# A change to a kernel

A Trainium2 kernel in Tile for eight cores. Each change is traced through the code before it is run; then its result is given, and at the end why.

## The inputs

From the reference program:

~~~python
D_MODEL = 1024
BATCH = 1
SEQ = 256
DEPTH = 2
HEAD_DIM = 64
EPS = 1e-6
WIN_Q_HEADS = 6
WIN_KV_HEADS = 2
WIN_GROUP = WIN_Q_HEADS // WIN_KV_HEADS
WINDOW = 128
WIN_BLOCK = WINDOW
DIFF_HEADS = 4
DIFF_QK_DIM = HEAD_DIM // 2
DIFF_V_DIM = HEAD_DIM
Q_BLOCK = 128
DN_HEADS = 6
DN_DK = HEAD_DIM
DN_DV = HEAD_DIM
DN_CHUNK = 64
CONV_W = 5
WIN_WIDTH = WIN_Q_HEADS * HEAD_DIM
DIFF_WIDTH = DIFF_HEADS * DIFF_V_DIM
DN_WIDTH = DN_HEADS * DN_DV
MIX_WIDTH = WIN_WIDTH + DIFF_WIDTH + DN_WIDTH
IN_SPLITS = (
    WIN_Q_HEADS * HEAD_DIM,
    WIN_KV_HEADS * HEAD_DIM,
    WIN_KV_HEADS * HEAD_DIM,
    DIFF_HEADS * 2 * DIFF_QK_DIM,
    DIFF_HEADS * 2 * DIFF_QK_DIM,
    DIFF_HEADS * DIFF_V_DIM,
    DN_HEADS * (2 * DN_DK + DN_DV),
    DN_HEADS * DN_DV,
    2 * DN_HEADS,
    2 * DN_HEADS,
)
MIX_IN = sum(IN_SPLITS)
D_FF = 2752
kernel_name = 'hybrid_parallel_head_encoder'
~~~

The reference program's inputs, by name, type and shape, before any split over the cores:

~~~text
x: bfloat16 [1, 256, 1024]
ln_ffn1: bfloat16 [2, 1024]
ffn1_w_in: bfloat16 [2, 1024, 5504]
ffn1_w_out: bfloat16 [2, 2752, 1024]
ln_mix: bfloat16 [2, 1024]
w_mix_in: bfloat16 [2, 1024, 2968]
conv_w: bfloat16 [2, 5, 1152]
sink_logits: bfloat16 [2, 6]
diff_lambda: bfloat16 [2, 4, 32]
diff_norm_g: bfloat16 [2, 64]
dn_A_log: bfloat16 [2, 2, 6]
dn_dt_bias: bfloat16 [2, 2, 6]
dn_norm_g: bfloat16 [2, 64]
w_mix_out: bfloat16 [2, 1024, 1024]
ln_ffn2: bfloat16 [2, 1024]
ffn2_w_in: bfloat16 [2, 1024, 5504]
ffn2_w_out: bfloat16 [2, 2752, 1024]
ln_final: bfloat16 [1024]
~~~

## The kernel

This version passes the check below. Parts that the changes do not touch are left out, as marked.

~~~python
import math
import numpy as np
import concourse.bass as bass
from concourse import dve_ops, mybir
ALU = mybir.AluOpType
AF = mybir.ActivationFunctionType
AX = mybir.AxisListType
BF = mybir.dt.bfloat16
F32 = mybir.dt.float32
F16 = mybir.dt.float16
G = [list(range(8))]
EIGHT = ("core_a", "core_b", "hbm")
NEG = -1.0e30
EPS = 1e-6
HC = (115, 115, 114)
def input_shard_spec():
    return {
        "ffn1_w_out": (None, None, EIGHT),
        "ffn2_w_out": (None, None, EIGHT),
        "w_mix_in": (None, EIGHT, None),
        "w_mix_out": (None, None, EIGHT),
    }
# ... lines 23 to 41 left out
def kernel(tc, ins, outs):
    nc = tc.nc
    V, S, PE, P, SY = nc.vector, nc.scalar, nc.tensor, nc.gpsimd, nc.sync
# ... lines 45 to 47 left out
    def table(name, arr):
        arr = arr.reshape(arr.shape[0], -1)
        tabs[name] = nc.inline_tensor(np.ascontiguousarray(arr), name=name)
        return tabs[name]
# ... lines 52 to 57 left out
    NOSYNC = mybir.DependencyInfo(mybir.DependencyClass.Sync, mybir.DependencyReason.DATA)
    with (
        tc.sbuf_pool(name="cst", bufs=1) as cst,
        tc.sbuf_pool(name="wts", bufs=1) as wts,
        tc.sbuf_pool(name="rcv", bufs=1) as rcv,
        tc.sbuf_pool(name="wk", bufs=2) as wk,
        tc.sbuf_pool(name="w1", bufs=1) as w1p,
        tc.psum_pool(name="ps", bufs=8) as psp,
    ):
        idf = cst.tile([128, 128], F32, name="idf")
        S.dma_start(out=idf[:], in_=t_id[:, :])
        tri = cst.tile([128, 2, 128], BF, name="tri")
        S.dma_start(out=tri[:].rearrange("p a b -> p (a b)"), in_=t_tri[:, :])
        gr = cst.tile([13, 128], BF, name="gr")
        S.dma_start(out=gr[0:8], in_=ins["ln_ffn1"][0, :].rearrange("(c p) -> c p", p=128))
        S.preload_act_table_set("natural_log_exp_and_others")
        pid = SY.snap(SY.partition_id())
        hd = SY.snap(pid % 6)
        dh = SY.snap(pid // 2)
        zw = cst.tile([128, 512], BF, name="zw")
        V.memset(zw[:], 0.0)
        def warm(n, dep=None, w=512):
            wb_ = psp.tile([128, 512], F32, name="bank")
            for _ in range(n):
                i = PE.matmul(wb_[:, 0:w], lhsT=zw[:, 0:128], rhs=zw[:, 0:w], start=True, stop=True)
                if dep is not None:
                    tc.add_manual_dep(i.ins, dep.ins.name, NOSYNC, reason="order")
        def order(i, dep):
            tc.add_manual_dep(i.ins, dep.ins.name, NOSYNC, reason="order")
            return i
        def bank():
            return psp.tile([128, 512], F32, name="bank")
        pid_a = P.snap(P.partition_id())
        hd_a = P.snap(pid_a % 6)
        def cload(name, tab, shape, dt=BF, dep=None, pool=cst, eng=SY):
            t = pool.tile(shape, dt, name=name)
            flat = t[:] if len(shape) == 2 else t[:].rearrange(
                {3: "p a b -> p (a b)", 4: "p a b c -> p (a b c)", 5: "p a b c d -> p (a b c d)"}[len(shape)])
            i = eng.dma_start(out=flat, in_=tab[:, :])
            if dep is not None:
                tc.add_manual_dep(i.ins, dep.ins.name, NOSYNC, reason="pace")
            return t
        def load_rows():
            cr = cst.tile([10, 192], BF, name="cr")
            P.dma_start(out=cr[:].rearrange("a (s c) -> a s c", s=3),
                         in_=ins["conv_w"][:].rearrange("l t (s c) -> (l t) s c", s=3)[:, :, bass.ds(hd_a * 64, 64)])
            sr = cst.tile([1, 266], BF, name="sr")
# ... lines 105 to 108 left out
            nr = cst.tile([4, 64], BF, name="nr")
# ... lines 110 to 116 left out
        xt = [w1p.tile([128, 1024], BF, name=f"zm{h}") for h in range(2)]
        for h in range(2):
            SY.dma_start(out=xt[h][:], in_=x[0, h * 128 : (h + 1) * 128, :])
        cr, nr, sr = load_rows()
        wi, wo = {}, {}
        def load_wi(name, l, dep=None):
            t = wts.tile([128, 8, 688], BF, name=f"wi_{name}")
            w = ins[f"{name}_w_in"]
            for k in range(2):
                for c in range(0, 8, 2):
                    i = SY.dma_start(
                        out=t[:, c : c + 2, k * 344 : (k + 1) * 344],
                        in_=w[l, c * 128 : (c + 2) * 128, bass.ds(pid * 344 + k * 2752, 344)].rearrange(
# ... lines 130 to 132 left out
                    if dep is not None:
                        tc.add_manual_dep(i.ins, dep.ins.name, NOSYNC, reason="pace")
            wi[name, l] = t
        def load_wo(name, l, dep=None):
            t = wts.tile([115, 8, 3, 128], BF, name=f"wo_{name}")
            w = ins[f"{name}_w_out"][l].rearrange("(r h) f -> r h f", r=8)
            ii = []
            ii.append(SY.dma_start(out=t[:, :, 0:2, :].rearrange("p r c f -> p r (c f)"),
                                   in_=w[:, 0:230, :].rearrange("r (p c) f -> p r (c f)", c=2)))
            ii.append(SY.dma_start(out=t[0:114, :, 2, :], in_=w[:, 230:344, :].rearrange("r p f -> p r f")))
            if dep is not None:
                for i in ii:
                    tc.add_manual_dep(i.ins, dep.ins.name, NOSYNC, reason="pace")
            wo[name, l] = t
# ... lines 147 to 149 left out
        def load_wm(l, dep=None):
            t = w1p.tile([128, 2968], BF, name="wmraw")
            for a, b in ((1408, 2968), (0, 1408)):
                i = SY.dma_start(out=t[:, a:b], in_=ins["w_mix_in"][l][:, a:b])
                if dep is not None:
                    tc.add_manual_dep(i.ins, dep.ins.name, NOSYNC, reason="pace")
            wmraw[l] = t
        def pack_wm(l, part, engs):
            src = wmraw[l]
            if l not in wpk:
                wpk[l] = (w1p.tile([128, 8, 132], BF, name="wpka"), w1p.tile([128, 8, 512], BF, name="wpkb"))
            pk = wpk[l][part]
            n = [0]
            def cp(o, i):
                e = engs[n[0] % len(engs)]
                n[0] += 1
                (e.copy if e is S else e.tensor_copy)(o, i)
            def six(off, base):
                cp(pk[:, 0:6, off : off + 64], src[:, base : base + 384].rearrange("p (r c) -> p r c", c=64))
                cp(pk[:, 6:8, off : off + 64], src[:, base : base + 128].rearrange("p (r c) -> p r c", c=64))
            def kv(off, base):
                for a, b, s in ((0, 3, 0), (3, 6, 1), (6, 8, 0)):
                    cp(pk[:, a:b, off : off + 64],
                       src[:, base + 64 * s : base + 64 * s + 64].unsqueeze(1).broadcast_to([128, b - a, 64]))
            def pair(off, base):
                cp(pk[:, :, off : off + 64].rearrange("p (a b) c -> p a b c", b=2),
                   src[:, base : base + 256].rearrange("p (a c) -> p a c", c=64).unsqueeze(2).broadcast_to([128, 4, 2, 64]))
            if part == 0:
                six(0, 1408)
                six(64, 1792)
                for a, b in ((0, 6), (6, 8)):
                    (P if engs[0] is P else V).tensor_scalar(out=pk[:, a:b, 128:130], in0=src[:, 2944:2956].rearrange("p (j r) -> p r j", j=2)[:, 0 : b - a],
                                    scalar1=-1.0, scalar2=None, op0=ALU.mult)
                    cp(pk[:, a:b, 130:132], src[:, 2956:2968].rearrange("p (j r) -> p r j", j=2)[:, 0 : b - a])
            else:
                six(0, 2176)
                six(64, 2560)
# ... lines 187 to 192 left out
        def send_wm(l, part):
            send((wma if part == 0 else wmb)[l][:], wpk[l][part][:], rearrange="R p S f -> S p R f")
        wmo = {}
        def load_wmo(l, dep=None):
            a = wts.tile([128, 6, 128], BF, name=f"wmoa{l}")
            b = wts.tile([64, 4, 128], BF, name=f"wmob{l}")
            w = ins["w_mix_out"][l]
            ii = [
                SY.dma_start(out=a[0:64], in_=w[0:384].rearrange("(r p) f -> p r f", p=64)),
                SY.dma_start(out=a[64:128], in_=w[640:1024].rearrange("(r p) f -> p r f", p=64)),
                SY.dma_start(out=b[:], in_=w[384:640].rearrange("(r p) f -> p r f", p=64)),
            ]
            if dep is not None:
                for i in ii:
                    tc.add_manual_dep(i.ins, dep.ins.name, NOSYNC, reason="pace")
# ... lines 208 to 211 left out
        xo = cst.tile([128, 2, 128], BF, name="xo")
        SY.dma_start(out=xo[:], in_=x[0, :, bass.ds(pid * 128, 128)].rearrange("(h p) d -> p h d", p=128))
        def paced(dep, **kw):
            i = SY.dma_start(**kw)
            if dep is not None:
                tc.add_manual_dep(i.ins, dep.ins.name, NOSYNC, reason="pace")
        gcol = {}
        gall = cst.tile([128, 13], F32, name="gall")
        ghalf = cst.tile([128, 13], F32, name="ghalf")
        gfin = cst.tile([128, 128], BF, name="gfin")
        prm = {}
        def lam_init(l):
            return 0.8 - 0.6 * math.exp(-0.3 * l)
        def load_prm():
# ... lines 226 to 230 left out
            pall = cst.tile([128, 330], F32, name="pall")
# ... lines 232 to 234 left out
            sm = cst.tile([128, 2, 14], F32, name="sm")
            V.memset(sm[:, :, 10:12], 0.0)
            V.tensor_copy(sm[:, :, 12:14], pall[:, 68:72].rearrange("p (l j) -> p l j", l=2))
            S.activation(sm[:, :, 1:3], pall[:, 64:68].rearrange("p (l j) -> p l j", l=2), AF.Exp)
            dl = pall[:, 74:330].rearrange("p (a b) -> p a b", b=32)
            pr = cst.tile([128, 4, 32], F32, name="pr")
            V.tensor_tensor(out=pr[:], in0=dl[:, 0::2, :], in1=dl[:, 1::2, :], op=ALU.mult)
            V.reduce_sum(sm[:, :, 8:10], pr[:].rearrange("p (l m) b -> p l m b", l=2), axis=AX.X)
            for l in range(2):
                dq = cst.tile([128, 5, 128], BF, name=f"dgq{l}")
                dv = cst.tile([64, 5, 64], BF, name=f"dgv{l}")
                for t in range(5):
                    sc = pall[:, 5 * l + t : 5 * l + t + 1]
                    if l == 0:
                        S.activation(dq[:, t, :], idb[:], AF.Copy, scale=sc)
                    else:
                        P.tensor_scalar(out=dq[:, t, :], in0=idb[:], scalar1=sc, scalar2=None, op0=ALU.mult)
                for t in range(5):
                    sc = pall[0:64, 16 + 5 * l + t : 17 + 5 * l + t]
                    if l == 0:
                        S.activation(dv[:, t, :], idb[0:64, 0:64], AF.Copy, scale=sc)
                    else:
                        P.tensor_scalar(out=dv[:, t, :], in0=idb[0:64, 0:64], scalar1=sc, scalar2=None, op0=ALU.mult)
                prm[l] = dict(dq=dq, dv=dv, sm=sm[:, l])
# ... lines 259 to 263 left out
            V.tensor_scalar(out=sm[:, :, 1:3], in0=sm[:, :, 1:3], scalar1=-1.0, scalar2=None, op0=ALU.mult)
            S.activation(sm[:, :, 8:10], sm[:, :, 8:10], AF.Exp)
            V.tensor_tensor(out=sm[:, :, 7:8], in0=sm[:, :, 9:10], in1=sm[:, :, 8:9], op=ALU.subtract)
            for l in range(2):
                V.tensor_scalar(out=sm[:, l, 7:8], in0=sm[:, l, 7:8], scalar1=-lam_init(l), scalar2=None, op0=ALU.add)
        idb = cst.tile([128, 128], BF, name="idb")
        V.tensor_copy(idb[:], idf[:])
        idh = cst.tile([128, 128], F16, name="idh")
        x0id = cst.tile([128, 1, 2, 128], F16, name="x0id")
        ura = cst.tile([128, 2, 3, 128], BF, name="ura")
        urb = cst.tile([128, 2, 2, 128], BF, name="urb")
        mk = cst.tile([128, 2, 3, 128], BF, name="mk")
        bo = cst.tile([128, 128], BF, name="bo")
        def late_consts():
# ... lines 278 to 283 left out
            for b in range(2):
                V.tensor_copy(urb[:, :, b, :], tri[:])
                V.tensor_scalar(out=mk[:, :, 2 * b, :], in0=tri[:], scalar1=-1.0, scalar2=-NEG, op0=ALU.add, op1=ALU.mult)
            V.memset(bo[:], 0.0)
            V.memset(bo[0:64, 0:64], 1.0)
            V.memset(bo[64:128, 64:128], 1.0)
        onef = cst.tile([128, 128], F32, name="onef")
        V.memset(onef[:], 1.0)
        oneb = cst.tile([128, 128], BF, name="oneb")
        V.memset(oneb[:], 1.0)
        epsc = cst.tile([128, 1], F32, name="epsc")
        V.memset(epsc[:], EPS)
        qkb = cst.tile([128, 1], F32, name="qkb")
        V.memset(qkb[0:64, :], math.log(0.125))
        V.memset(qkb[64:128, :], 0.0)
        biast = cst.tile([128, 772], F32, name="biast")
        per = biast[:, 768:770]
        ra, rx, rs, ro, rd, rxt = {}, {}, {}, {}, {}, {}
        rf = {}
        bufs = []
        for h in range(2):
            t = rcv.tile([115, 8, 3, 128], BF, name=f"ra{h}")
            bufs += [t[:]]
            for l in range(2):
                for n in ("ffn1", "ffn2"):
                    ra[n, l, h] = t
        for l in range(2):
            for ni, n in enumerate(("mix", "ffn2", "nxt")):
                for h in range(2):
                    if n == "nxt" and l == 1:
                        rx[n, l, h] = rcv.tile([128, 8, 128], BF, name=f"rx_{n}{l}{h}")
                        rf[h] = rcv.tile([128, 8, 1], F32, name=f"rf{h}")
                        bufs += [rx[n, l, h][:], rf[h][:]]
                        continue
                    par = (3 * l + ni) % 2
                    if (par, h) not in rxt:
                        rxt[par, h] = rcv.tile([128, 8, 128], BF, name=f"rx{par}{h}")
                        bufs += [rxt[par, h][:]]
                    rx[n, l, h] = rxt[par, h]
                    rs[n, l, h] = rcv.tile([8, 128], BF, name=f"rs_{n}{l}{h}")
                    bufs += [rs[n, l, h][:]]
            for h in range(2):
                ro[l, h] = rcv.tile([128, 8, 128], BF, name=f"ro{l}{h}")
                bufs += [ro[l, h][:]]
            rd[l] = rcv.tile([64, 8, 128], BF, name=f"rd{l}")
            wma[l] = rcv.tile([128, 8, 132], BF, name=f"wma{l}")
            wmb[l] = rcv.tile([128, 8, 512], BF, name=f"wmb{l}")
            bufs += [rd[l][:], wma[l][:], wmb[l][:]]
        nsem = 62
        with tc.collective(replica_groups=G, shared_outs=bufs, sems=nsem) as cc:
            sem_i = [0]
            def send(dst, src, repeat=None, rearrange=None):
                s = cc.sems[sem_i[0]]
                sem_i[0] += 1
                kw = dict(repeat=repeat) if repeat else dict(rearrange=rearrange)
                inc = cc.remote_dma_broadcast_einops(dst, src, remote_sem=s, **kw)
                cc.wait_inc(s, inc, acquire=[dst])
# ... lines 341 to 344 left out
            g0 = cst.tile([128, 8], F32, name="g0")
            V.tensor_copy(g0[:], b[:, 0:8])
            rstd0 = []
            for h in range(2):
# ... lines 349 to 355 left out
                junk = w1p.tile([128, 1024], BF, name="sw")
                ssc = cst.tile([128, 1], F32, name=f"ssc{h}")
                S.activation(junk[:], xt[h][:], AF.Square, accum_out=ssc[:])
                dg = cst.tile([128, 128], F32, name=f"dg{h}")
# ... lines 360 to 362 left out
                r = wk.tile([128, 128], F32, name="rstd")
                S.activation(r[:], b[:, 0:128], AF.Ln, scale=1.0 / 1024, bias=epsc[:])
                S.activation(r[:], r[:], AF.Exp, scale=-0.5)
                rstd0.append(r)
            warm(3)
            xres = [cst.tile([128, 128], F32, name=f"xres{h}") for h in range(2)]
            gx = [cst.tile([128, 128], F32, name=f"gx{h}") for h in range(2)]
            def own_slices():
# ... lines 371 to 373 left out
                V.tensor_scalar(out=ghalf[:], in0=gall[:], scalar1=0.5, scalar2=None, op0=ALU.mult)
                for key, j in ((("ffn1", 1), 8), (("mix", 0), 9), (("mix", 1), 10), (("ffn2", 0), 11), (("ffn2", 1), 12)):
                    gcol[key] = (gall[:, j : j + 1], ghalf[:, j : j + 1])
                b = bank()
                for h in range(2):
                    PE.matmul(b[:, h * 128 : (h + 1) * 128], lhsT=xo[:, h, :], rhs=idb[:], start=True, stop=True)
                for h in range(2):
                    V.tensor_copy(xres[h][:], b[:, h * 128 : (h + 1) * 128])
                    scale_gx(h, ("mix", 0))
            rs_i = [None]
            def rstd_row(key, dep):
                b = bank()
                order(PE.matmul(b[:, 0:128], lhsT=oneb[0:8, :], rhs=rs[key][:], start=True, stop=True), dep)
                r = wk.tile([128, 128], F32, name="rstd")
                S.activation(r[:], b[:, 0:128], AF.Ln, scale=1.0 / 1024, bias=epsc[:])
                rs_i[0] = S.activation(r[:], r[:], AF.Exp, scale=-0.5)
                return r
            def silu(dst, src, shape, tag, dep=None, mul=V):
                p_, f_ = shape
                c = wk.tile([128, f_], F32, name=f"sc{tag}")
                e = wk.tile([128, f_], F32, name=f"se{tag}")
                i = V.tensor_scalar(out=c[0:p_, :], in0=src, scalar1=-80.0, scalar2=None, op0=ALU.max)
                if dep is not None:
                    order(i, dep)
                S.activation(e[0:p_, :], c[0:p_, :], AF.Exp, scale=-1.0)
                S.activation(e[0:p_, :], e[0:p_, :], AF.Ln, bias=1.0)
                j = S.activation(e[0:p_, :], e[0:p_, :], AF.Exp, scale=-1.0)
                mul.tensor_tensor(out=dst, in0=c[0:p_, :], in1=e[0:p_, :], op=ALU.mult)
                return i, j
            def publish(h, b_ap, factor, key, gk):
                V.scalar_tensor_tensor(out=xres[h][:], in0=b_ap, scalar=float(factor), in1=xres[h][:], op0=ALU.mult, op1=ALU.add)
                xg = wk.tile([128, 128], BF, name="xg")
                V.scalar_tensor_tensor(out=xg[:], in0=b_ap, scalar=gcol[gk][1 if factor == 0.5 else 0],
                                       in1=gx[h][:], op0=ALU.mult, op1=ALU.add)
                send(rx[key + (h,)][:], xg[:], repeat="R p t -> S p R t")
                sq = wk.tile([128, 128], BF, name="sq")
                V.tensor_tensor(out=sq[:], in0=xres[h][:], in1=xres[h][:], op=ALU.mult)
                def fin(dep=None):
                    b2 = bank()
                    i = PE.matmul(b2[0:1, 0:128], lhsT=oneb[:, 0:1], rhs=sq[:], start=True, stop=True)
                    if dep is not None:
                        order(i, dep)
                    ssm[0] = i
                    s1 = wk.tile([1, 128], BF, name="s1")
                    S.copy(s1[:], b2[0:1, 0:128])
                    send(rs[key + (h,)][:], s1[:], repeat="R p t -> S (R p) t")
                pend.append(fin)
            pend, ssm = [], [None]
            def flush(dep=None):
                while pend:
                    pend.pop(0)(dep)
            def scale_gx(h, gk):
                S.activation(gx[h][:], xres[h][:], AF.Copy, scale=gcol[gk][0])
            def ffn(name, l, rhs, rstds, kin, key, gk, last=False, gnext=None, mid=None):
                w = wi[name, l]
                first = None
                rstds = rstds or {}
                r1, late_ = [], None
                for h in range(2):
                    act = wk.tile([115, 3, 128], BF, name="act")
                    for grp in ((0,), (1,), (2,)):
                        n = len(grp)
                        m = HC[grp[0]]
                        b = bank()
                        bv = b[:].rearrange("p (c g t) -> p c g t", c=2, g=2)
                        for ci, c in enumerate(grp):
                            for gu in range(2):
                                base, step = gu * 344 + (c if c < 2 else 230), 2 if c < 2 else 1
                                for k in range(8):
                                    i = PE.matmul(bv[0:m, ci, gu, :], lhsT=w[:, k, base : base + step * (m - 1) + 1 : step],
                                                  rhs=rhs[h][:, k, :], start=(k == 0), stop=(k == 7))
                                    first = first or i
                                if kin is not None and h == 0:
                                    if (c, gu) == (0, 0):
                                        rstds[0] = rstd_row(kin + (0,), i)
                                    if (c, gu) == ((1, 0) if kin[0] == "ffn2" else (2, 0)):
                                        rstds[1] = rstd_row(kin + (1,), i)
                                        r1 = [rs_i[0]]
                        flush(i)
                        g = wk.tile([115, 128], F32, name="fg", bufs=3)
                        i1 = V.custom_op(dve_ops.TENSOR_MUL_SAT, out=g[0:m], in0=b[0:m, 0:128], in1=rstds[h][0:m], s0=3.0e38, s1=-80.0)
                        e = wk.tile([115, 128], F32, name="fe", bufs=3)
                        j = S.activation(e[0:m], g[0:m], AF.Exp, scale=-1.0)
                        if r1 and r1[0] is not None:
                            order(j, r1[0])
                            r1 = [None]
                        if late_ is not None:
                            late_(i1)
                        S.activation(e[0:m], e[0:m], AF.Ln, bias=1.0)
                        S.activation(e[0:m], e[0:m], AF.Exp, scale=-1.0)
                        u = wk.tile([115, 128], F32, name="fu", bufs=3)
                        V.tensor_tensor(out=u[0:m], in0=b[0:m, 128:256], in1=rstds[h][0:m], op=ALU.mult)
                        V.tensor_tensor(out=u[0:m], in0=u[0:m], in1=g[0:m], op=ALU.mult)
                        def late_(dep, act=act, u=u, e=e, m=m, c=grp[0], h=h):
                            i2 = V.tensor_tensor(out=act[0:m, c, :], in0=u[0:m], in1=e[0:m], op=ALU.mult)
                            if dep is not None:
                                order(i2, dep)
                            send(ra[name, l, h][0:m, :, c : c + 1, :], act[0:m, c : c + 1, :], repeat="R p c t -> S p R c t")
                late_(None)
                if mid is not None:
                    mid(i)
                wt = wo[name, l]
                ob_ = [bank(), bank()]
                def outmm(h, cs):
                    for c in cs:
                        for r in range(8):
                            a, ww = ra[name, l, h][0 : HC[c], r, c, :], wt[0 : HC[c], r, c, :]
                            o = PE.matmul(ob_[h][:, 0:128], lhsT=a if last else ww, rhs=ww if last else a,
                                          start=(c == 0 and r == 0), stop=(c == 2 and r == 7))
                    return o
                outmm(0, (0, 1, 2))
                warm(2, outmm(1, (0, 1)), 256)
                for h in range(2):
# ... lines 487 to 489 left out
                    if last:
                        xn = wk.tile([128, 128], F32, name="xn")
                        V.scalar_tensor_tensor(out=xn[:], in0=b[:, 0:128], scalar=0.5, in1=xresT[h][:], op0=ALU.mult, op1=ALU.add)
                        fs = wk.tile([128, 128], BF, name="fs")
                        V.tensor_tensor(out=fs[:], in0=xn[:], in1=gfin[:], op=ALU.mult)
                        send(rx[key + (h,)][:], fs[:], repeat="R p t -> S p R t")
                        sqj = wk.tile([128, 128], BF, name="sq")
                        fss_ = wk.tile([128, 1], F32, name="fsp")
                        S.activation(sqj[:], xn[:], AF.Square, accum_out=fss_[:])
                        send(rf[h][:], fss_[:], repeat="R p t -> S p R t")
                    else:
                        publish(h, b[:, 0:128], 0.5, key, gk)
                        if h == 0:
                            flush()
                        if gnext is not None:
                            scale_gx(h, gnext)
                return first
            def mixer(l, key, gk, gnext, on_conv):
                sm, dgq, dgv = prm[l]["sm"], prm[l]["dq"], prm[l]["dv"]
                wa_, w = wma[l], wmb[l]
                kin = ("mix", l)
                st = {}
                def proj(o, wt, h, lo, dep=None):
                    for k in range(8):
                        i = PE.matmul(o, lhsT=wt[:, k, lo : lo + 128], rhs=rx[kin + (h,)][:, k, :], start=(k == 0), stop=(k == 7))
                        if dep is not None and k == 0:
                            order(i, dep)
                    return i
                def headnorm(src, n, tag):
                    sq = w1p.tile([64, n], BF, name=f"hsq{tag}")
                    i = S.activation(sq[:], src, AF.Square)
                    b = bank()
                    PE.matmul(b[0:64, 0:n], lhsT=oneb[0:64, 0:64], rhs=sq[:], start=True, stop=True)
                    r = w1p.tile([64, n], F32, name=f"hr{tag}")
                    S.activation(r[:], b[0:64, 0:n], AF.Ln, scale=1.0 / 64, bias=epsc[0:64])
                    S.activation(r[:], r[:], AF.Exp, scale=-0.5)
                    return r, i
                rst = w1p.tile([128, 2, 132], F32, name="rstm")
                rr = rst[:, :, 0:128]
                owin = w1p.tile([64, 2, 128], BF, name="owin")
                odn = w1p.tile([128, 2, 128], BF, name="odn")
                bt = w1p.tile([128, 2, 2, 2], F32, name="bt")
                def halves(ap):
                    return ap.rearrange("p (a b) -> p a b", a=2)
                def main():
                    xq = w1p.tile([128, 260], BF, name="xq")
                    V.memset(xq[:, 0:2], 0.0)
                    V.memset(xq[:, 258:260], 0.0)
                    t4 = w1p.tile([128, 2, 4], F32, name="t4")
# ... lines 539 to 563 left out
                    n4 = w1p.tile([128, 2, 4], F32, name="n4")
# ... lines 565 to 567 left out
                    sp = w1p.tile([128, 2, 4], F32, name="sp")
                    V.scalar_tensor_tensor(out=sp[:], in0=t4[:], scalar=0.0, in1=n4[:], op0=ALU.max, op1=ALU.add)
                    gg = w1p.tile([128, 2, 2], F32, name="gg")
                    V.tensor_tensor(out=gg[:], in0=sp[:, :, 2:4], in1=sm[:, 1:3].unsqueeze(1).broadcast_to([128, 2, 2]), op=ALU.mult)
                    ghl = w1p.tile([128, 2, 2, 2], BF, name="ghl")
                    V.tensor_copy(ghl[:, 0], gg[:])
                    V.tensor_tensor(out=ghl[:, 1], in0=gg[:], in1=ghl[:, 0], op=ALU.subtract)
                    sqk = w1p.tile([128, 256], F32, name="sqk")
                    st["silu"] = silu(sqk[:], cq[:, 0:256], (128, 256), "a")
                    S.activation(bt[:, 0], sp[:, :, 0:2], AF.Exp, scale=-1.0)
                    bhl = w1p.tile([128, 2, 2, 2], BF, name="bhl")
# ... lines 579 to 590 left out
                    ngc = w1p.tile([128, 4], F32, name="ngc")
# ... lines 592 to 619 left out
                    s2 = w1p.tile([128, 256], BF, name="s2")
# ... lines 621 to 625 left out
                    rn = w1p.tile([128, 256], F32, name="rn")
# ... lines 627 to 629 left out
                    for d in range(2):
                        dt_ = w1p.tile([128, 3, 128], F16, name=f"dec{d}")
# ... lines 632 to 636 left out
                    for d in range(2):
                        t_ = w1p.tile([128, 3, 128], F16, name=f"decb{d}")
# ... lines 639 to 643 left out
                    kt = w1p.tile([64, 256], F16, name="kt")
                    V.tensor_tensor(out=kt[:], in0=sqk[64:128, :], in1=rn[64:128, :], op=ALU.mult)
                    XY = [bank(), bank()]
# ... lines 647 to 658 left out
                    for d in range(2):
                        t_ = w1p.tile([128, 3, 128], F16, name=f"nt{d}")
# ... lines 661 to 663 left out
                        m_ = w1p.tile([128, 3, 2, 128], F16, name=f"ntm{d}")
# ... lines 665 to 667 left out
                    for d in range(2):
                        u = w1p.tile([128, 2, 128], F16, name=f"ut{d}")
# ... lines 670 to 676 left out
                    def mul(o, lhsT, rhs, acc=False):
                        for m in range(2):
                            i = PE.matmul(o[:, m * 128 : (m + 1) * 128], lhsT=lhsT if lhsT is idh_ else lhsT[:, m, :],
                                          rhs=rhs if rhs is idh_ else rhs[:, m, :], start=not acc, stop=True, skip_group_check=acc)
                        return i
                    def evac(eng, name, src, n=2, pool=None):
                        t_ = (pool or wk).tile([128, n, 128], F16, name=name)
                        (eng.copy if eng is S else eng.tensor_copy)(t_[:].rearrange("p m i -> p (m i)"), src)
                        return t_
                    idh_ = idh[:]
                    D2 = range(2)
                    E = (V, S)
# ... lines 689 to 695 left out
                    Z = [evac(E[d], f"z{d}", b[d][:, 0:256]) for d in D2]
# ... lines 697 to 723 left out
                    T = []
# ... lines 725 to 729 left out
                    T = [evac(E[d], f"xy{d}", XY[d][:], 4) for d in D2]
                    yield 1
                    for j in (1, 2):
                        X, Y = [T[d][:, 0:2] for d in D2], [T[d][:, 2:4] for d in D2]
# ... lines 734 to 763 left out
                        if j == 1:
                            T = [evac(E[d], f"xy{d}", XY[d][:], 4) for d in D2]
                        else:
                            Y = [evac(E[d], f"yt{d}", y_[d]) for d in D2]
# ... lines 768 to 770 left out
                    for d in range(2):
                        b = bank()
                        i = PE.matmul(b[:, 0:64], lhsT=Y[d][:, 0, :], rhs=vb[:, d, d, :], start=True, stop=True)
                        u = w1p.tile([128, 64], BF, name=f"uw{d}")
# ... lines 775 to 777 left out
                    for d in range(2):
                        b = bank()
                        i = PE.matmul(b[:, 0:64], lhsT=nt[d][:, 1, :], rhs=uw[d][:], start=True, stop=True)
                        u = w1p.tile([128, 64], BF, name=f"rv{d}")
# ... lines 782 to 788 left out
                    for d in range(2):
                        b = bank()
                        i = PE.matmul(b[:, 0:64], lhsT=Y[d][:, 1, :], rhs=rv[d][:], start=True, stop=True)
                        u = w1p.tile([128, 64], BF, name=f"un{d}")
# ... lines 793 to 801 left out
                    oz = w1p.tile([64, 256], F32, name="oz")
# ... lines 803 to 806 left out
                def fill():
                    pv = bank()
                    xv = w1p.tile([64, 260], BF, name="xv")
                    zc = w1p.tile([64, 256], F32, name="zc")
# ... lines 811 to 816 left out
                    aq = w1p.tile([128, 256], BF, name="aq")
                    ak = w1p.tile([128, 256], BF, name="ak")
# ... lines 819 to 827 left out
                    def at(lev, i):
                        order(i, zm[lev])
                    zg = w1p.tile([64, 256], F32, name="zg")
                    silu(zg[:], zc[:], (64, 256), "a", zm[0])
                    st["zg"] = zg
                    tv = w1p.tile([128, 2, 128], BF, name="tvv")
# ... lines 834 to 836 left out
                    qt = w1p.tile([64, 256], F16, name="qt")
# ... lines 838 to 845 left out
                    vv = w1p.tile([128, 128], F32, name="vv")
                    silu(vv[:], cv[:, 0:128], (128, 128), "b", mul=P)
                    vb = w1p.tile([128, 2, 2, 64], BF, name="vb")
# ... lines 849 to 851 left out
                    qs = w1p.tile([128, 128], BF, name="qs")
# ... lines 853 to 856 left out
                    dsm = w1p.tile([128, 8], F32, name="dsm")
# ... lines 858 to 860 left out
                    sd = w1p.tile([128, 2, 256], F32, name="zm0")
                    pe = w1p.tile([128, 2, 256], BF, name="pe")
# ... lines 863 to 877 left out
                    for d in range(2):
                        t_ = w1p.tile([128, 3, 128], F16, name=f"pt{d}")
# ... lines 880 to 887 left out
                    wsm = w1p.tile([128, 8], F32, name="wsm")
                    sw = w1p.tile([128, 2, 256], F32, name="zm1")
# ... lines 890 to 894 left out
                    for k in range(8):
                        (PE.matmul(b[:, 0:128], lhsT=rx[kin + (1,)][:, k, :], rhs=w[:, k, 384:512], start=(k == 0), stop=(k == 7)))
                    S.activation(tv[:, 1, :], b[:, 0:128], AF.Copy, scale=rst[:, 1, 128:129])
                    yield
                    V.reciprocal(dsm[:, 4:6], dsm[:, 2:4])
                    V.tensor_tensor(out=dsm[:, 5:6], in0=dsm[:, 5:6], in1=sm[:, 7:8], op=ALU.mult)
                    dd = w1p.tile([128, 2, 128], F16, name="dd")
# ... lines 902 to 904 left out
                    pw = w1p.tile([128, 2, 256], BF, name="pw")
                    for q in range(2):
                        S.activation(pw[:, q, :], sw[:, q, :], AF.Exp, scale=-1.0, bias=wsm[:, q : q + 1], accum_out=wsm[:, 2 + q : 3 + q])
                    S.activation(wsm[:, 4:6], wsm[:, 0:2], AF.Exp, bias=sm[:, 0:1])
                    b = bank()
                    for t in range(2):
                        for m in range(2):
                            (PE.matmul(b[:, t * 128 : (t + 1) * 128], lhsT=pe[:, m, t * 128 : (t + 1) * 128], rhs=dd[:, m, :], start=(m == 0), stop=(m == 1)))
                    pdt = w1p.tile([128, 256], BF, name="pdt")
                    S.copy(pdt[:], b[:, 0:256])
                    yield
                    V.tensor_tensor(out=wsm[:, 2:4], in0=wsm[:, 2:4], in1=wsm[:, 4:6], op=ALU.add)
                    V.reciprocal(wsm[:, 6:8], wsm[:, 2:4])
                    dw = w1p.tile([128, 2, 128], F16, name="dw")
# ... lines 919 to 925 left out
                    dsend = w1p.tile([64, 128], BF, name="dsend")
                    dsi = V.scalar_tensor_tensor(out=dsend[:], in0=bo_[0:64, 0:128], scalar=sm[0:64, 5:6], in1=r[:], op0=ALU.mult, op1=ALU.mult)
                    order(dsi, st["rv"])
                    send(rd[l][:], dsend[:], repeat="R p t -> S p R t")
                    b = bank()
                    for t in range(2):
                        for q in range(2):
                            order(PE.matmul(b[:, t * 256 + q * 128 : t * 256 + (q + 1) * 128], lhsT=pw[:, q, t * 128 : (t + 1) * 128], rhs=dw[:, q, :], start=True, stop=True), st["unm"])
                    pwt = w1p.tile([128, 2, 256], BF, name="pwt")
                    S.copy(pwt[:].rearrange("p t q -> p (t q)"), b[:])
                    yield
                    b = bank()
                    for t in range(2):
                        order(PE.matmul(b[0:64, 0:256], lhsT=tv[:, t, 0:64], rhs=pwt[:, t, :], start=(t == 0), stop=(t == 1)), st["last"])
                    order(V.tensor_copy(owin[:].rearrange("p a b -> p (a b)"), b[0:64, 0:256]), st["un"])
                    for h in range(2):
                        send(ro[l, h][0:64], owin[:, h, :], repeat="R p t -> S p R t")
# ... lines 943 to 951 left out
                wa, wb = wmo[l]
                bb = [bank(), bank()]
                for h in range(2):
                    for d in range(4):
                        i = PE.matmul(bb[h][:, 0:128], lhsT=wb[:, d, :], rhs=rd[l][:, 2 * d + h, :], start=(d == 0), stop=False)
                warm(4, dep=i)
                for h in range(2):
                    for r_ in range(6):
                        i = PE.matmul(bb[h][:, 0:128], lhsT=wa[:, r_, :], rhs=ro[l, h][:, r_, :], start=False, stop=(r_ == 5))
                warm(1, dep=i)
                for h in range(2):
                    publish(h, bb[h][:, 0:128], 1.0, key, gk)
                    flush()
                    warm(1 + h, ssm[0])
                for h in range(2):
                    scale_gx(h, gnext) if gnext is not None else None
                if l == 0:
                    send_wm(1, 0)
                    send_wm(1, 1)
            def mid0(i):
                own_slices()
            late = {}
            def conv0(dep):
                late["lv"] = cload("lv", t_lv, [128, 3, 128], dep=dep)
                paced(dep, out=biast[:], in_=t_bias[bass.ds(pid * 128, 128), :])
                load_wmo(0, dep)
                load_wi("ffn2", 0, dep)
                load_wo("ffn2", 0, dep)
                load_wm(1, dep)
                load_wi("ffn1", 1, dep)
                load_wo("ffn1", 1, dep)
                load_wmo(1, dep)
                paced(dep, out=gfin[:], in_=ins["ln_final"][bass.ds(pid * 128, 128)].unsqueeze(0).broadcast_to([128, 128]))
            def conv1(dep):
                load_wi("ffn2", 1, dep)
                load_wo("ffn2", 1, dep)
            pack_wm(0, 0, [V])
            send_wm(0, 0)
# ... lines 990 to 992 left out
            late_consts()
            ffn("ffn1", 0, xg0, dict(enumerate(rstd0)), None, ("mix", 0), ("mix", 0), gnext=("ffn2", 0), mid=mid0)
            mixer(0, ("ffn2", 0), ("ffn2", 0), ("ffn1", 1), conv0)
            ffn("ffn2", 0, [rx["ffn2", 0, h] for h in range(2)], None, ("ffn2", 0),
                ("nxt", 0), ("ffn1", 1), gnext=("mix", 1))
            ffn("ffn1", 1, [rx["nxt", 0, h] for h in range(2)], None, ("nxt", 0),
                ("mix", 1), ("mix", 1), gnext=("ffn2", 1))
            mixer(1, ("ffn2", 1), ("ffn2", 1), None, conv1)
            xresT = []
            def mid_last(i):
                b = bank()
                for h in range(2):
                    order(PE.matmul(b[:, h * 128 : (h + 1) * 128], lhsT=xres[h][:], rhs=idf[:], start=True, stop=True), i)
                for h in range(2):
                    t_ = cst.tile([128, 128], F32, name=f"xresT{h}")
                    V.tensor_copy(t_[:], b[:, h * 128 : (h + 1) * 128])
                    xresT.append(t_)
            ffn("ffn2", 1, [rx["ffn2", 1, h] for h in range(2)], None, ("ffn2", 1),
                ("nxt", 1), None, last=True, mid=mid_last)
            for h in range(2):
                fr = rx["nxt", 1, h]
                ss = wk.tile([128, 1], F32, name="fss")
                V.reduce_sum(ss[:], rf[h][:].rearrange("p r o -> p (r o)"), axis=AX.X)
                S.activation(ss[:], ss[:], AF.Ln, scale=1.0 / 1024, bias=epsc[:])
                S.activation(ss[:], ss[:], AF.Exp, scale=-0.5)
                fo = wk.tile([128, 8, 128], BF, name="fo")
                V.tensor_scalar(out=fo[:], in0=fr[:], scalar1=ss[:], scalar2=None, op0=ALU.mult)
                SY.dma_start(out=out[0, h * 128 : (h + 1) * 128, :], in_=fo[:].rearrange("p r d -> p (r d)"))
            assert sem_i[0] == nsem, sem_i[0]
~~~

## The check

Each version is built for the chip and then run in the instruction-level simulator with its race detector on. The run must end, and the outputs must be finite and agree with the reference within bounds. A version can fail by a data race, a semaphore race, a deadlock, NaN or inf, wrong values, a read of memory that it has not written, or a refusal by the build. The simulator fills memory that was never written with NaN and refuses most reads of bytes that still belong to an earlier tile. Tile gives a tile its slot at its first write; tiles of one tag take their slots in the order in which the code first writes them, while other ready work may be reordered; a deadlock over slots is found when the kernel is built. The race detector takes semaphore waits and drains, with what follows from them, as order. Queue order serves between TensorE's matmuls and transposes, except in the row-tile case below; on another engine it does not order a compute instruction's write after an earlier compute instruction's read, whatever the distance. It also counts as data races, when nothing orders them, two engines on one PSUM bank and 32-partition quadrant, reads included; two matmuls from different row tiles of one tiling mode into one bank and quadrant; and two Pool instructions in which different Q7 cores both read or both write the same 16 partitions, the cores being counted from each operand's start partition. A wait on an engine's compute instruction covers its earlier compute instructions. Most reads of SBUF or PSUM bytes last written under another tensor's name are refused, padding included.

## Change 1, to the kernel above

~~~diff
--- before.py
+++ after.py
@@ -12,7 +12,7 @@
 EIGHT = ("core_a", "core_b", "hbm")
 NEG = -1.0e30
 EPS = 1e-6
-HC = (115, 115, 114)
+HC = (128, 128, 88)
 def input_shard_spec():
     return {
         "ffn1_w_out": (None, None, EIGHT),
@@ -134,12 +134,12 @@
                         tc.add_manual_dep(i.ins, dep.ins.name, NOSYNC, reason="pace")
             wi[name, l] = t
         def load_wo(name, l, dep=None):
-            t = wts.tile([115, 8, 3, 128], BF, name=f"wo_{name}")
+            t = wts.tile([128, 8, 3, 128], BF, name=f"wo_{name}")
             w = ins[f"{name}_w_out"][l].rearrange("(r h) f -> r h f", r=8)
             ii = []
             ii.append(SY.dma_start(out=t[:, :, 0:2, :].rearrange("p r c f -> p r (c f)"),
-                                   in_=w[:, 0:230, :].rearrange("r (p c) f -> p r (c f)", c=2)))
-            ii.append(SY.dma_start(out=t[0:114, :, 2, :], in_=w[:, 230:344, :].rearrange("r p f -> p r f")))
+                                   in_=w[:, 0:256, :].rearrange("r (p c) f -> p r (c f)", c=2)))
+            ii.append(SY.dma_start(out=t[0:88, :, 2, :], in_=w[:, 256:344, :].rearrange("r p f -> p r f")))
             if dep is not None:
                 for i in ii:
                     tc.add_manual_dep(i.ins, dep.ins.name, NOSYNC, reason="pace")
@@ -302,7 +302,7 @@
         rf = {}
         bufs = []
         for h in range(2):
-            t = rcv.tile([115, 8, 3, 128], BF, name=f"ra{h}")
+            t = rcv.tile([128, 8, 3, 128], BF, name=f"ra{h}")
             bufs += [t[:]]
             for l in range(2):
                 for n in ("ffn1", "ffn2"):
@@ -400,14 +400,16 @@
                 j = S.activation(e[0:p_, :], e[0:p_, :], AF.Exp, scale=-1.0)
                 mul.tensor_tensor(out=dst, in0=c[0:p_, :], in1=e[0:p_, :], op=ALU.mult)
                 return i, j
-            def publish(h, b_ap, factor, key, gk):
-                V.scalar_tensor_tensor(out=xres[h][:], in0=b_ap, scalar=float(factor), in1=xres[h][:], op0=ALU.mult, op1=ALU.add)
+            def publish(h, b_ap, factor, key, gk, later=None):
                 xg = wk.tile([128, 128], BF, name="xg")
-                V.scalar_tensor_tensor(out=xg[:], in0=b_ap, scalar=gcol[gk][1 if factor == 0.5 else 0],
-                                       in1=gx[h][:], op0=ALU.mult, op1=ALU.add)
+                i = V.scalar_tensor_tensor(out=xg[:], in0=b_ap, scalar=gcol[gk][1 if factor == 0.5 else 0],
+                                           in1=gx[h][:], op0=ALU.mult, op1=ALU.add)
                 send(rx[key + (h,)][:], xg[:], repeat="R p t -> S p R t")
                 sq = wk.tile([128, 128], BF, name="sq")
-                V.tensor_tensor(out=sq[:], in0=xres[h][:], in1=xres[h][:], op=ALU.mult)
+                def res(dep):
+                    order(V.scalar_tensor_tensor(out=xres[h][:], in0=b_ap, scalar=float(factor), in1=xres[h][:], op0=ALU.mult, op1=ALU.add), dep)
+                    V.tensor_tensor(out=sq[:], in0=xres[h][:], in1=xres[h][:], op=ALU.mult)
+                    pend.append(fin)
                 def fin(dep=None):
                     b2 = bank()
                     i = PE.matmul(b2[0:1, 0:128], lhsT=oneb[:, 0:1], rhs=sq[:], start=True, stop=True)
@@ -417,7 +419,10 @@
                     s1 = wk.tile([1, 128], BF, name="s1")
                     S.copy(s1[:], b2[0:1, 0:128])
                     send(rs[key + (h,)][:], s1[:], repeat="R p t -> S (R p) t")
-                pend.append(fin)
+                if later is None:
+                    res(i)
+                else:
+                    later.append((res, i))
             pend, ssm = [], [None]
             def flush(dep=None):
                 while pend:
@@ -430,46 +435,47 @@
                 rstds = rstds or {}
                 r1, late_ = [], None
                 for h in range(2):
-                    act = wk.tile([115, 3, 128], BF, name="act")
+                    act = wk.tile([128, 3, 128], BF, name="act")
                     for grp in ((0,), (1,), (2,)):
                         n = len(grp)
                         m = HC[grp[0]]
-                        b = bank()
-                        bv = b[:].rearrange("p (c g t) -> p c g t", c=2, g=2)
-                        for ci, c in enumerate(grp):
-                            for gu in range(2):
-                                base, step = gu * 344 + (c if c < 2 else 230), 2 if c < 2 else 1
-                                for k in range(8):
-                                    i = PE.matmul(bv[0:m, ci, gu, :], lhsT=w[:, k, base : base + step * (m - 1) + 1 : step],
-                                                  rhs=rhs[h][:, k, :], start=(k == 0), stop=(k == 7))
-                                    first = first or i
-                                if kin is not None and h == 0:
-                                    if (c, gu) == (0, 0):
-                                        rstds[0] = rstd_row(kin + (0,), i)
-                                    if (c, gu) == ((1, 0) if kin[0] == "ffn2" else (2, 0)):
-                                        rstds[1] = rstd_row(kin + (1,), i)
-                                        r1 = [rs_i[0]]
+                        c = grp[0]
+                        b = [bank(), bank()]
+                        for gu in range(2):
+                            base, step = gu * 344 + (c if c < 2 else 256), 2 if c < 2 else 1
+                            for k in range(8):
+                                i = PE.matmul(b[gu][0:m, 0:128], lhsT=w[:, k, base : base + step * (m - 1) + 1 : step],
+                                              rhs=rhs[h][:, k, :], start=(k == 0), stop=(k == 7))
+                                first = first or i
+                            if kin is not None and h == 0:
+                                if (c, gu) == (0, 0):
+                                    rstds[0] = rstd_row(kin + (0,), i)
+                                if (c, gu) == ((1, 0) if kin[0] == "ffn2" else (2, 0)):
+                                    rstds[1] = rstd_row(kin + (1,), i)
+                                    r1 = [rs_i[0]]
                         flush(i)
-                        g = wk.tile([115, 128], F32, name="fg", bufs=3)
-                        i1 = V.custom_op(dve_ops.TENSOR_MUL_SAT, out=g[0:m], in0=b[0:m, 0:128], in1=rstds[h][0:m], s0=3.0e38, s1=-80.0)
-                        e = wk.tile([115, 128], F32, name="fe", bufs=3)
+                        g = wk.tile([128, 128], F32, name="fg", bufs=3)
+                        i1 = V.custom_op(dve_ops.TENSOR_MUL_SAT, out=g[0:m], in0=b[0][0:m, 0:128], in1=rstds[h][0:m], s0=3.0e38, s1=-80.0)
+                        e = wk.tile([128, 128], F32, name="fe", bufs=3)
                         j = S.activation(e[0:m], g[0:m], AF.Exp, scale=-1.0)
                         if r1 and r1[0] is not None:
                             order(j, r1[0])
                             r1 = [None]
                         if late_ is not None:
-                            late_(i1)
+                            late_(i1, j)
                         S.activation(e[0:m], e[0:m], AF.Ln, bias=1.0)
-                        S.activation(e[0:m], e[0:m], AF.Exp, scale=-1.0)
-                        u = wk.tile([115, 128], F32, name="fu", bufs=3)
-                        V.tensor_tensor(out=u[0:m], in0=b[0:m, 128:256], in1=rstds[h][0:m], op=ALU.mult)
+                        u = wk.tile([128, 128], F32, name="fu", bufs=3)
+                        V.tensor_tensor(out=u[0:m], in0=b[1][0:m, 0:128], in1=rstds[h][0:m], op=ALU.mult)
                         V.tensor_tensor(out=u[0:m], in0=u[0:m], in1=g[0:m], op=ALU.mult)
-                        def late_(dep, act=act, u=u, e=e, m=m, c=grp[0], h=h):
+                        def late_(dep, jd, act=act, u=u, e=e, m=m, c=grp[0], h=h):
+                            i3 = S.activation(e[0:m], e[0:m], AF.Exp, scale=-1.0)
+                            if jd is not None:
+                                order(i3, jd)
                             i2 = V.tensor_tensor(out=act[0:m, c, :], in0=u[0:m], in1=e[0:m], op=ALU.mult)
                             if dep is not None:
                                 order(i2, dep)
                             send(ra[name, l, h][0:m, :, c : c + 1, :], act[0:m, c : c + 1, :], repeat="R p c t -> S p R c t")
-                late_(None)
+                late_(None, None)
                 if mid is not None:
                     mid(i)
                 wt = wo[name, l]
@@ -959,8 +965,11 @@
                     for r_ in range(6):
                         i = PE.matmul(bb[h][:, 0:128], lhsT=wa[:, r_, :], rhs=ro[l, h][:, r_, :], start=False, stop=(r_ == 5))
                 warm(1, dep=i)
-                for h in range(2):
-                    publish(h, bb[h][:, 0:128], 1.0, key, gk)
+                later = []
+                for h in range(2):
+                    publish(h, bb[h][:, 0:128], 1.0, key, gk, later)
+                for h in range(2):
+                    later[h][0](later[1][1])
                     flush()
                     warm(1 + h, ssm[0])
                 for h in range(2):
~~~

### Trace

1. The hunks in order.
   - `HC` becomes (128, 128, 88).
   - `load_wo` has a 128-partition tile, split at row 256.
   - `ra{h}` has 128 partitions.
   - `publish` computes `xg` first. The `xres` update and `sq` move into `res`, which may be deferred through `later`.
   - `ffn` uses tiles of 128 partitions (`act`, `fg`, `fe`, `fu`) and two PSUM banks per group, one for gate and one for up. The last `Exp` moves into `late_`, with a new edge to `j`.
   - The end of `mixer` publishes both halves, then runs both `res`.

2. Do the hidden-column indices still pair? 128+128+88 = 344.
   - Gate: c=0 takes `0:255:2`, columns 0..254; c=1 takes 1..255; c=2 takes `256:344:1`. Up adds 344: c=1 ends at 599, and c=2 takes 600..687 inside 688.
   - In `load_wo`, `(p c)` with c=2 over rows 0:256 puts row 2p+c at partition p, slot c, for p up to 127. Rows 256:344 go to `t[0:88, :, 2, :]`.
   - `outmm` reads `ra[...][0:HC[c], r, c, :]` against `wt[0:HC[c], r, c, :]`, so hidden index 2p+c meets row 2p+c, and 256+p meets 256+p. Every index occurs once.

3. Is anything unwritten read? For c=2 only partitions 0:88 are written in `act`, `ra` and `wo`, and only 0:88 are read: `g[0:m]`, `e[0:m]`, `u[0:m]`, `act[0:m, c : c + 1, :]`, then `0 : HC[c]`. Partitions 88..127 of slot 2 have no reader in the printed code. Lines 147-149 and part of `load_wi` are left out; nothing is concluded from them.

4. Do the new shapes suit the engines? K=88 starts at partition 0, as K=128 does. The Trainium skill's PSUM page says that 65 to 96 output partitions run with a 128-column tile; on the row side 88 exceeds 64, so it is not a 64-row tile, and both operands start at row 0. A second row-tile position in one bank does not arise. The `outmm` output covers all 128 partitions whatever K is, so written bits agree across the chain. SBUF reserves rows on all 128 partitions anyway, so 115 to 128 costs no bytes.

5. PSUM banks in a group. `b = [bank(), bank()]`; first writes run `b[0]` at gu=0, then, for h=0 with `kin`, the `rstd_row` bank, then `b[1]`. The slot comes at first write, so code order is kept. Could eight slots lock?
   - First trip, ffn2 l=0, c=0: b[0], rstd bank, b[1], then the b2 bank of a pending `fin`: four.
   - c=1: b[0], rstd bank for half 1, b[1]: seven. c=2: b[0] takes the eighth, and b[1] needs a release.
   - The c=0 gate bank is freed by `i1` once `rstds[0]` exists, and the rstd bank by its `Ln`; neither depends on a later matmul. The b2 bank is freed by `S.copy(s1[:], ...)`.
   - Last trip, h=1, c=2: its banks need V reads of the older h=0 groups, which use `rstds[0]`, already issued. Then `ob_` and a `warm` bank follow.

   No release waits on a bank that still needs that release. Gate reads by V and up writes by PE now fall in different banks, and each start=True has its own bank, so neither group can clear the other's bits.

6. The moved `Exp`. Trip n writes `e_n` by `j`, then `Ln`. Trip n+1 writes `g`, `e` by its own `j`, then calls `late_(i1, j)`: `i3` on `e_n` after that `j`, then `i2` after `i1`. Two `fe` tiles live together, three slots; the third can be opened only after trip n+1's call has consumed `e_n`. `u_n` likewise lives until `i2`, and `u_{n+1}` is written after that call. The defaults `act=act, u=u, e=e, m=m, c=grp[0], h=h` bind the right trip, also from h=0 c=2 to h=1 c=0. The last call passes None twice, and both edges are guarded.

7. Does `i3` after `j` make a cycle across cores? With `kin[0] == "ffn2"`, `j` of c=1 is ordered after `rs_i[0]`, which needs every core's `rs` half 1. So the ra send of c=0 now waits for that. For ffn2, both `fin`s were flushed in the mixer loop. For `nxt`, half 1's `fin` is flushed at `flush(i)` of c=0, with `i` depending on rx half 0 and local weights; its send precedes, in code, the ra send of c=0. In that case `r1` arises at c=2 anyway. No `s1` send depends on an ra send of the same ffn.

8. `publish` with `later=None`: `i` is the `xg` op; `res(i)` orders the `xres` update after it, then writes `sq` and appends `fin`. `fin` is defined before `res` runs. `xg` reads `gx`, not `xres`, so its value does not change. `scale_gx` comes after `publish` returns, so it reads the new `xres` and overwrites `gx` after `xg` read it.

9. In the mixer: `later` becomes [(res0, i0), (res1, i1)]. h=0 runs `res0(i1)`, flushes fin0 and warms on `ssm[0]`; h=1 runs `res1(i1)`, flushes fin1. Does `i1` need anything of `res0`? It reads `bb[1]`, `gx[1]` and `gcol[gk]` and writes an `xg` slot; two slots hold xg0 and xg1, and older ones depend only on finished sends. `sq` first writes come in order sq0, sq1. Banks `bb[0]`, `bb[1]` are held longer, with b2 and warm banks beside them: well under eight. Only V reads `bb`.

10. Semaphores and receive buffers. The send count is unchanged: three per half per ffn, two per publish; `assert sem_i[0] == nsem` holds. Mixer sends go xg0, xg1, s1_0, s1_1, each with its own semaphore, numbered alike on every core. Is rx half 1 overwritten too soon? In mixer 1 `ffn2` shares parity 0 with `nxt` l=0. Its readers are gate and up matmuls in ffn1 l=1; both feed `act`, which feeds every core's `outmm`, the mix rx, and so any xg of mixer 1. For `ra{h}`, a peer's new write needs rx half h from this core, hence `ob_[h]` finished. The earlier xg1 send rests on the same chains and never on `s1_0`.

11. Weighing. Indices pair, partial rows are read only where written, slots suffice, and the new edges point backwards in code. The riskiest new access is the late `Exp` on `e_n` beside the next trip's `fe`; `bufs=3` and the call before the next `Ln` close it. Some risk stays in left-out lines and in unprinted bank use. The forecast is a pass.

Verdict before the run: it passes the check (chance of passing: 83 in 100).

### Result

The version passed the check.

## Why change 1 passed

A near version read memory that it had not written, or went out of bounds:

~~~text
concourse.bass_interp.WorkerFailure: Worker process crashed during simulation: 1 (exit code 1), 2 (exit code 1), 3 (exit code 1), 4 (exit code 1), 5 (exit code 1), 6 (exit code 1), 8 (exit code 1)
Worker 1 raised RuntimeError: Attempt to read data for sbuf tensor sq_1373 (id: 225) accessed memory that's potentially conflicting with
- sq_634 (line 408, id: 110)
(The other workers' errors are in this exception's `raised`, and on stderr.)
~~~

From that version to this one:

~~~diff
--- before.py
+++ after.py
@@ -410,8 +410,5 @@
                     order(V.scalar_tensor_tensor(out=xres[h][:], in0=b_ap, scalar=float(factor), in1=xres[h][:], op0=ALU.mult, op1=ALU.add), dep)
                     V.tensor_tensor(out=sq[:], in0=xres[h][:], in1=xres[h][:], op=ALU.mult)
-                if later is None:
-                    res(i)
-                else:
-                    later.append((res, i))
+                    pend.append(fin)
                 def fin(dep=None):
                     b2 = bank()
@@ -423,5 +420,8 @@
                     S.copy(s1[:], b2[0:1, 0:128])
                     send(rs[key + (h,)][:], s1[:], repeat="R p t -> S (R p) t")
-                pend.append(fin)
+                if later is None:
+                    res(i)
+                else:
+                    later.append((res, i))
             pend, ssm = [], [None]
             def flush(dep=None):
~~~

The easiest place to break was the deferred `fin` in the mixer. `fin` reads `sq` in `PE.matmul(b2[0:1, 0:128], lhsT=oneb[:, 0:1], rhs=sq[:], ...)`, and `res`, now postponed, is what writes `sq`. `flush` runs everything in the list: `while pend: pend.pop(0)(dep)`. So a `fin` may enter `pend` only after its own `sq` is written. The passing version puts `pend.append(fin)` inside `res`, directly behind the multiply into `sq`. The first `flush()` after `later[0][0](later[1][1])` then finds only half 0's `fin`. `res(i)` also stands below `def fin`, so the name is bound when `res` runs.

In the near version `publish` itself ended with `pend.append(fin)`. Both halves were queued before either `res` ran, and the first `flush()` issued half 1's matmul before `res` of half 1 wrote its `sq`. The message says that a read of `sq_1373` met memory conflicting with `sq_634`, an earlier tile of that name. The pair is likely half 1's matmul and the slot's previous owner; the message does not name the instruction.

The deciding rule comes from the code and from the checker's refusal of bytes that still belong to an earlier tile. No run here settles the chip.

The trace in hindsight. Steps 8 and 9 decided it: `res` "writes `sq` and appends `fin`", so the first flush takes `fin` of half 0 alone.

Step 5 is false in "then the b2 bank of a pending `fin`: four": before ffn2 the mixer's two `flush()` calls empty `pend`, as step 7 says. The count is three, then six, then eight with both banks of c=2.

Step 6 is false in "the third can be opened only after trip n+1's call has consumed `e_n`": that is code order alone, and no edge holds the third `fe` back. Three live tiles fit three slots; it is the fourth that needs the slot of `e_n`.

Step 7 is too wide in "No `s1` send depends on an ra send of the same ffn": the `s1` that an ffn publishes at its end does, through `ob_`. It holds for the `rs` rows that the ffn reads, which is what the cycle question needs.

Step 4 is false in resting 88 partitions on "run with a 128-column tile": the page's sentence on that tile is not about trn2. For trn2 it gives the partitions whose written bits a first matmul clears, ⌈88/32⌉·32 = 96.

Step 11 ranked the late `Exp` as riskiest; the near run failed at `sq`. The run settles, for the checker, the doubts over bank slots and unprinted lines. No step's conclusion rested on a guess at left-out lines.

To carry over. When a change defers the write of a tile whose reader waits in a queue of closures, check that the reader is queued only after that write, since a flush that drains the whole list also issues the readers of the other half.
